# Rescheduling of the two-layer kernel: first-head fill and query take, timing of the first pair factors, and staging of the final projection's weight blocks over two raw buffers

A Trainium2 kernel in raw Bass, reviewed for correctness before it was run.

## The reference

~~~python
import jax, jax.numpy as jnp
from jax import lax
import numpy as np
D_MODEL = 1024
BATCH = 1
SEQ = 1024
DEPTH = 2
N_MIXERS = 2
EPS = 1e-6
A_HEADS = 8
A_HEAD_DIM = D_MODEL // A_HEADS
A_KEY_DIM = A_HEADS * A_HEAD_DIM
A_VAL_DIM = A_HEADS * A_HEAD_DIM
A_QKV_DIM = 2 * A_KEY_DIM + A_VAL_DIM
A_IN_DIM = A_QKV_DIM + A_VAL_DIM + 2 * A_HEADS
CONV_WIDTH = 4
CHUNK = 64
B_HEADS = 8
B_HEAD_DIM = D_MODEL // B_HEADS
B_WIDTH = B_HEADS * B_HEAD_DIM
B_IN_DIM = 4 * B_WIDTH
Q_BLOCK = 128
N_A_LAYERS = (DEPTH + 1) // 2
N_B_LAYERS = DEPTH // 2
kernel_name = 'hybrid_gated_deltanet_stick_breaking'
def rmsnorm(x, w):
    xf = x.astype(jnp.float32)
    y = xf * lax.rsqrt(jnp.mean(xf * xf, axis=-1, keepdims=True) + EPS) * w.astype(jnp.float32)
    return y.astype(x.dtype)
def l2norm(x):
    xf = x.astype(jnp.float32)
    return xf * lax.rsqrt(jnp.sum(xf * xf, axis=-1, keepdims=True) + EPS)
def causal_depthwise_conv(x, w):
    K, C = w.shape
    return lax.conv_general_dilated(
        x, w[:, None, :].astype(x.dtype), window_strides=(1,), padding=[(K - 1, 0)],
        dimension_numbers=('NWC', 'WIO', 'NWC'), feature_group_count=C)
def chunk_gated_delta_rule(q, k, v, g, beta):
    Bsz, T, H, Dk = q.shape
    Dv = v.shape[-1]
    N = T // CHUNK
    def to_chunks(a):
        a = a.reshape((Bsz, N, CHUNK, H) + a.shape[3:])
        return jnp.moveaxis(a, 3, 2)
    q, k, v, g, beta = map(to_chunks, (q, k, v, g, beta))
    g = jnp.cumsum(g, axis=-1)
    idx = jnp.arange(CHUNK)
    causal = idx[:, None] >= idx[None, :]
    strict = idx[:, None] > idx[None, :]
    decay = jnp.exp(jnp.where(causal, g[..., :, None] - g[..., None, :], -jnp.inf))
    kb = k * beta[..., None]
    vb = v * beta[..., None]
    lower = jnp.where(strict, jnp.einsum('bnhik,bnhjk->bnhij', kb, k) * decay, 0.0)
    tri = lower + jnp.eye(CHUNK, dtype=jnp.float32)
    rhs = jnp.concatenate([vb, kb * jnp.exp(g)[..., None]], axis=-1)
    sol = lax.linalg.triangular_solve(tri, rhs, left_side=True, lower=True)
    u = sol[..., :Dv]
    w = sol[..., Dv:]
    attn_intra = jnp.einsum('bnhik,bnhjk->bnhij', q, k) * decay
    q_g = q * jnp.exp(g)[..., None]
    k_tail = k * jnp.exp(g[..., -1:] - g)[..., None]
    g_last = jnp.exp(g[..., -1])
    xs = tuple(jnp.moveaxis(a, 1, 0) for a in (u, w, attn_intra, q_g, k_tail, g_last))
    def step(S, inp):
        u_i, w_i, a_i, qg_i, kt_i, gl_i = inp
        v_new = u_i - jnp.einsum('bhck,bhkv->bhcv', w_i, S)
        o_i = jnp.einsum('bhck,bhkv->bhcv', qg_i, S) + jnp.einsum('bhij,bhjv->bhiv', a_i, v_new)
        S = S * gl_i[..., None, None] + jnp.einsum('bhck,bhcv->bhkv', kt_i, v_new)
        return S, o_i
    S0 = jnp.zeros((Bsz, H, Dk, Dv), jnp.float32)
    _, o = lax.scan(step, S0, xs)
    return o.transpose(1, 0, 3, 2, 4).reshape(Bsz, T, H, Dv)
def gated_deltanet_branch(h, w_in, conv_w, a_log, dt_bias, o_norm, w_out):
    Bsz, T, _ = h.shape
    proj = h @ w_in
    qkv, z, b_logit, a_logit = jnp.split(
        proj, [A_QKV_DIM, A_QKV_DIM + A_VAL_DIM, A_QKV_DIM + A_VAL_DIM + A_HEADS], axis=-1)
    qkv = jax.nn.silu(causal_depthwise_conv(qkv, conv_w))
    q, k, v = jnp.split(qkv, [A_KEY_DIM, 2 * A_KEY_DIM], axis=-1)
    q = l2norm(q.reshape(Bsz, T, A_HEADS, A_HEAD_DIM)) * (A_HEAD_DIM ** -0.5)
    k = l2norm(k.reshape(Bsz, T, A_HEADS, A_HEAD_DIM))
    v = v.reshape(Bsz, T, A_HEADS, A_HEAD_DIM).astype(jnp.float32)
    beta = jax.nn.sigmoid(b_logit.astype(jnp.float32))
    g = -jnp.exp(a_log.astype(jnp.float32)) * jax.nn.softplus(
        a_logit.astype(jnp.float32) + dt_bias.astype(jnp.float32))
    o = chunk_gated_delta_rule(q, k, v, g, beta)
    o = rmsnorm(o, o_norm) * jax.nn.silu(z.reshape(Bsz, T, A_HEADS, A_HEAD_DIM).astype(jnp.float32))
    return o.reshape(Bsz, T, A_VAL_DIM).astype(h.dtype) @ w_out
def stick_breaking_branch(h, w_in, w_out):
    Bsz, T, _ = h.shape
    proj = h @ w_in
    q, k, v, gate = jnp.split(proj, 4, axis=-1)
    def heads(t):
        return t.reshape(Bsz, T, B_HEADS, B_HEAD_DIM).transpose(0, 2, 1, 3)
    q, k, v = heads(q), heads(k), heads(v)
    nb = T // Q_BLOCK
    q_blocks = q.reshape(Bsz, B_HEADS, nb, Q_BLOCK, B_HEAD_DIM).transpose(2, 0, 1, 3, 4)
    key_pos = jnp.arange(T)
    scale = B_HEAD_DIM ** -0.5
    def block(args):
        q_blk, start = args
        qpos = start + jnp.arange(Q_BLOCK)
        mask = key_pos[None, :] < qpos[:, None]
        z = jnp.einsum('bhqd,bhsd->bhqs', q_blk, k).astype(jnp.float32) * scale
        log_1m = jnp.where(mask, jax.nn.log_sigmoid(-z), 0.0)
        tail = lax.cumsum(log_1m, axis=3, reverse=True) - log_1m
        A = jnp.where(mask, jnp.exp(jax.nn.log_sigmoid(z) + tail), 0.0)
        return jnp.einsum('bhqs,bhsd->bhqd', A.astype(v.dtype), v)
    o = lax.map(block, (q_blocks, jnp.arange(nb) * Q_BLOCK))
    o = o.transpose(1, 0, 3, 2, 4).reshape(Bsz, T, B_WIDTH)
    return (o * jax.nn.silu(gate)) @ w_out
def setup_inputs(seed: int = 0) -> dict:
    key = jax.random.key(seed)
    ks = jax.random.split(key, 14)
    f32 = jnp.float32
    x = jax.random.normal(ks[0], (BATCH, SEQ, D_MODEL), f32)
    norm_w = 1.0 + 0.02 * jax.random.normal(ks[1], (DEPTH, D_MODEL), f32)
    a_w_in = jax.random.normal(ks[2], (N_A_LAYERS, D_MODEL, A_IN_DIM), f32) * D_MODEL ** -0.5
    a_conv_w = jax.random.normal(ks[3], (N_A_LAYERS, CONV_WIDTH, A_QKV_DIM), f32) * CONV_WIDTH ** -0.5
    a_a_log = jnp.log(jax.random.uniform(ks[4], (N_A_LAYERS, A_HEADS), f32, 1.0, 16.0))
    dt = jnp.exp(jax.random.uniform(ks[5], (N_A_LAYERS, A_HEADS), f32, np.log(1e-3), np.log(1e-1)))
    a_dt_bias = dt + jnp.log(-jnp.expm1(-dt))
    a_o_norm = 1.0 + 0.02 * jax.random.normal(ks[6], (N_A_LAYERS, A_HEAD_DIM), f32)
    a_w_out = jax.random.normal(ks[7], (N_A_LAYERS, A_VAL_DIM, D_MODEL), f32) * A_VAL_DIM ** -0.5
    b_w_in = jax.random.normal(ks[8], (N_B_LAYERS, D_MODEL, B_IN_DIM), f32) * D_MODEL ** -0.5
    b_w_out = jax.random.normal(ks[9], (N_B_LAYERS, B_WIDTH, D_MODEL), f32) * B_WIDTH ** -0.5
    final_norm_w = 1.0 + 0.02 * jax.random.normal(ks[10], (D_MODEL,), f32)
    return {'x': x, 'norm_w': norm_w, 'a_w_in': a_w_in, 'a_conv_w': a_conv_w, 'a_a_log': a_a_log,
            'a_dt_bias': a_dt_bias, 'a_o_norm': a_o_norm, 'a_w_out': a_w_out,
            'b_w_in': b_w_in, 'b_w_out': b_w_out, 'final_norm_w': final_norm_w}
def reference(x, norm_w, a_w_in, a_conv_w, a_a_log, a_dt_bias, a_o_norm, a_w_out, b_w_in, b_w_out, final_norm_w):
    h = x
    for i in range(DEPTH):
        u = rmsnorm(h, norm_w[i])
        j = i // N_MIXERS
        if i % N_MIXERS == 0:
            h = h + gated_deltanet_branch(u, a_w_in[j], a_conv_w[j], a_a_log[j], a_dt_bias[j],
                                          a_o_norm[j], a_w_out[j])
        else:
            h = h + stick_breaking_branch(u, b_w_in[j], b_w_out[j])
    return rmsnorm(h, final_norm_w)
_drawn_inputs = setup_inputs
def setup_inputs(seed=0):
    import zlib
    import numpy as np
    out = dict(_drawn_inputs(seed))
    spreads = {}
    factors = {}
    for name, (base, spread) in spreads.items():
        noise = np.random.default_rng([zlib.crc32(name.encode()), seed]).standard_normal(out[name].shape)
        drawn = base * np.exp(spread * noise) if base else spread * noise
        out[name] = __import__('jax').numpy.asarray(drawn.astype(out[name].dtype))
    for name, factor in factors.items():
        out[name] = (out[name] * factor).astype(out[name].dtype)
    return out
~~~

## The kernel before

This version passed the check below.

Parts that the change does not touch are left out, as marked.

~~~python
from contextlib import ExitStack
from math import log
import concourse.bass as bass
from concourse import mybir
ALU = mybir.AluOpType
ACT = mybir.ActivationFunctionType
F32 = mybir.dt.float32
F32R = mybir.dt.float32r
P = 128
D = 1024
T = 1024
KB = D // P
NC = T // P
H = 8
HALF = 512
MMS = 3 * KB
EPS = 1e-6
SMALL = 16
BLOCKS = P // SMALL
FIRST_LEVEL = 4
LEVELS = 4
SIDE = P // 2
BIG = 1e30
LN_EXP = "natural_log_exp_and_others"
SLOTS = 3 * NC
ROWS_AT = 7
LEVEL_AT = (None, 14, 17, 20)
TAPS_AT = {0: (8, 9), 1: (10, 11), 13: (0,), 14: (1, 2), 16: (3,), 17: (4, 5), 19: (6, 7)}
SLOT_FILL = (6, 9, 10, 8, 2, 8, 10, 11, 11, 11, 11, 11, 10, 8, 6, 6, 8, 6, 6, 8, 6, 6, 6, 8)
FILL_6 = (6, 9, 10, 8, 2, 8, 10, 9, 9, 9, 8, 8) + (6,) * 7 + (8, 6, 6, 6, 3)
FILL_7 = (10,) + (9,) * 23
HI_AT, LO_AT = (16, 4), (17, 13)
LO_AT_LAST = 5
EARLY = 6
HOME = 5
LATE_AT = {(6, 18): (6, 0), (7, 5): (6, 1), (7, 17): (7, 0)}
STEP_FILL = ((12, 23), (10, 15), (9, 13), (8, 11), (0, 15), (0, 12), (0, 2), (15, 23))
FIRST_FILL = 6
ORDER = ("p1", "p6", "p2", "p7", "p5", "p4", "p3")
SECOND_BANK = ("p6", "p7", "p4")
STARTS = ("p1", "p6", "p5")
BY_ACT, BY_DVE = ("p1", "p2"), ("p6", "p7", "p5", "p4", "p3")
PAIRS = 2 * H
RING = 4
class Signal:
    def __init__(self, handle, per, credit=0):
        self.handle, self.per, self.credit = handle, per, credit
    def wait(self, eng, rnd, n):
        eng.wait_ge(self.handle, (rnd + self.credit) * self.per + n)
def build(nc, x, norm_w, a_w_in, a_conv_w, a_a_log, a_dt_bias, a_o_norm, a_w_out,
          b_w_in, b_w_out, final_norm_w, out):
    V, A, G, PE = nc.vector, nc.scalar, nc.gpsimd, nc.tensor
    resid = nc.dram_tensor("resid", (2, KB, P, T), F32).ap()
    o_rows = nc.dram_tensor("o_rows", (EARLY, P, 2, T), F32).ap()
    b_rows = nc.dram_tensor("b_rows", (H - 1, P, 2, T), F32).ap()
# ... lines 56 to 61 left out
    with ExitStack() as ctx:
        def sb(name, shape, dt=F32, stack=ctx):
            return stack.enter_context(nc.sbuf_tensor(name, shape, dt))
        def sem(name):
            return ctx.enter_context(nc.semaphore(name))
        psum = ctx.enter_context(nc.psum_tensor("psum", [P, 8, HALF], F32))
# ... lines 68 to 89 left out
        NORM_COL, ONORM_COL = 96, 120
# ... lines 91 to 246 left out
        INV_MM = 3 * LEVELS - 3
        INV_EV = 3 * LEVELS - 4
# ... lines 249 to 285 left out
        engines = 5
        def arrive(eng):
            eng.drain().then_inc(phase, 1)
        def all_arrived(eng, n):
            eng.wait_ge(phase, engines * n)
        B_COLS = (0, D, 3 * D, 2 * D)
        SEQ = ["gate"] + [(part, h) for h in range(2) for part in "qkv"]
        for t in range(H):
            SEQ += [("z", t)] + ([(part, t + 2) for part in "qkv"] if t + 2 < H else [])
        SEQ += [("early", cb) for cb in range(KB)] + [("last", i) for i in range(2)]
        TAIL = [("out", cb) for cb in range(KB)] + [("again", cb) for cb in range(2, KB)]
        SEQ += TAIL
        NUMBER = {key: n for n, key in enumerate(SEQ)}
        FIRST, FREED = {}, {}
        n_groups = 0
        for key in SEQ:
            FIRST[key] = n_groups
            n_groups += 8 if key[0] == "last" else 1 if key in TAIL[2:-1] else 2
            FREED[key] = n_groups
        FREED["last", 0] -= 4
        FREED["out", 0] += 1
        LAST_GROUP = FIRST["last", 0]
        def heads_of(key):
            return EARLY if key[0] == "early" else 2 if key[0] == "last" else KB
        def buffer(key):
            return (NUMBER[key] + (key in TAIL)) % 2
        def tiles(t, key):
            slot = buffer(key)
            if key[0] == "last":
                return t[:, slot].rearrange("p (k c) m -> p k (c m)", k=2)
            return t[:, slot, 0:heads_of(key)]
        def kept(t, cb):
            i = cb - 2
            return t[:, i // 2, i % 2 * 2:i % 2 * 2 + 2, :].rearrange("p b (c m) -> p (b c) m", m=P)
        def is_kept(key):
            return key in TAIL[2:]
        def raw_tiles(key):
            return w_raw_b[:, key[1] % 2] if is_kept(key) else tiles(w_raw, key)
        def hi_tiles(key):
            return kept(t_hi, key[1]) if is_kept(key) else tiles(w_hi, key)
        def lo_tiles(key):
            return kept(t_lo, key[1]) if is_kept(key) else tiles(w_lo, key)
        def load_w(eng, key, src):
            n = NUMBER[key]
            if key in TAIL[2:4]:
                eng.wait_ge(s_lo, FACTORS)
            elif n >= 2:
                eng.wait_ge(lo_done, n - 1)
            eng.dma_start(raw_tiles(key), src).then_inc(w_in[n % 2], 16)
        def split_hi(key):
            n = NUMBER[key]
            A.wait_ge(w_in[n % 2], (n // 2 + 1) * 16)
            if key in (("out", 0), ("out", 1)):
                A.wait_ge(pair_ready, FACTORS - (key == ("out", 0)))
            elif is_kept(key):
                A.wait_ge(pair_ready, FACTORS)
            elif n >= 2:
                A.wait_ge(proj_ready, FREED[SEQ[n - 2]])
            A.activation(hi_tiles(key), raw_tiles(key), ACT.Copy).then_inc(hi_done, 1)
        def split_lo(key):
            G.wait_ge(hi_done, NUMBER[key] + 1)
            G.tensor_tensor(lo_tiles(key), raw_tiles(key), hi_tiles(key).bitcast(F32),
                            ALU.subtract).then_inc(lo_done, 1)
        def after_next(key):
            return SEQ[NUMBER[key] + 2]
        BY_K = ("gate", ("early", 0), ("out", 0))
        def products(key, first, last):
            n, by_k, ks = NUMBER[key], key in BY_K, heads_of(key)
            for m in range(first, last):
                if by_k:
# ... lines 356 to 358 left out
                if m == 0:
                    PE.wait_ge(lo_done, n + 1)
                if k == 0 and part == 0 and n > 0:
                    PE.wait_ge(proj_taken, FIRST[key] + half - 1)
                if key == ("out", 0) and k == 0 and part == 0:
                    PE.wait_ge(pair_dve, 5 * (PAIRS - 1) - half)
                if key == "gate" and half == 0 and part == 0:
                    PE.wait_ge(u_lo_done, k + 1)
# ... lines 367 to 380 left out
        def last_group(i):
            half, cb, key = i // KB, i % KB, ("last", i % KB // 4)
            PE.wait_ge(lo_done, NUMBER[key] + 1)
            PE.wait_ge(proj_taken, LAST_GROUP + i - 1)
            PE.wait_ge(ol_lo, 3 + half)
# ... lines 386 to 392 left out
        GROUP = 3 * KB // 2
        PAIR = 7 * GROUP
        FACTORS = 4 + 7 * (PAIRS - 1)
# ... lines 396 to 421 left out
        def factor_hi(f):
            if f < 4:
                A.wait_ge(pair_in[0], 32)
                A.wait_ge(proj_ready, LAST_GROUP + KB + (f // 2 + 1) * KB // 2)
            else:
                p, name = (f - 4) // 7 + 1, ORDER[(f - 4) % 7]
                if name in ("p5", "p6", "p7", "p3"):
                    A.wait_ge(s_made, 4 * p - 3 + ("p5", "p6", "p7", "p3").index(name))
                A.wait_ge(pair_in[p % 2], 32 * (p // 2 + 1))
                A.wait_ge(pair_ready, 3 if f < 6 else 4 if f < 8 else f - RING + 1)
            A.activation(ring(w_hi, f), left(f), ACT.Copy).then_inc(s_hi, 1)
        def factor_sums(p):
            raw = raw_of(p)
            G.wait_ge(pair_in[p % 2], 32 * (p // 2 + 1))
            if p > 1:
                G.wait_ge(s_lo, first_of(p) - 2)
# ... lines 438 to 447 left out
        LO_DVE = [(name, j) for name in ("p1", "p2", "b12", "p3", "p6") for j in range(KB // 2)]
        LO_POOL = [(name, j) for name in ("p5", "p7", "p4") for j in range(KB // 2)]
        HALF_KB = KB // 2
        T_ORDER = [("p5", j) for j in range(HALF_KB)] + [(name, j) for j in range(HALF_KB) for name in ("p7", "p6", "p4")]
        HI_ORDER = [(name, j) for name in ("p1", "p2") for j in range(HALF_KB)] + \
# ... lines 453 to 472 left out
        def pair_products(p, first, last):
            for m in range(first, last):
# ... lines 475 to 491 left out
                mm = PE.matmul(pair_bank(p, name), ring((w_hi, w_hi, w_lo)[part], f)[:, j],
                               right(*((u_hi, t_hi), (u_lo, t_lo), (u_hi, t_hi))[part], name, j),
                               start=name in STARTS and j == 0 and part == 0, stop=j == KB // 2 - 1 and part == 2,
                               skip_group_check=name not in STARTS)
                if j == KB // 2 - 1 and part == 2:
                    mm.then_inc(pair_ready, 1)
# ... lines 498 to 506 left out
        def tail_group(key):
            PE.wait_ge(lo_done, NUMBER["out", key[1]] + 1)
            PE.wait_ge(proj_taken, FIRST["out", 0] + (1, 3)[key[1] - 2] if key in TAIL[2:4] else FIRST[key] - 1)
            tail_products(key, FIRST[key], half_range(int(key[0] == "again")), range(KB)).then_inc(proj_ready, 1)
        SECOND_BANKS = (3, 5)
        OUT_AT = ((0, 1), (1, 3), (3, 5), (5, 6), (6, 7), (7, 7), (7, 7), (7, 7))
        SECOND_AT = {3: ((0, 2), (0, 0)), 4: ((2, 4), (0, 0)), 5: ((4, 6), (0, 1)), 6: ((6, 7), (1, 2)), 7: ((7, 7), (2, 4))}
        FIRST_HALVES = ((("out", 0), 1), (("out", 1), 1), (("out", 0), 0), (("out", 1), 0))
        def second_block(half, first, last):
            if first == 0 and last > 0:
                PE.wait_ge(lo_done, NUMBER["out", 1] + 1)
            for k in range(first, last):
                for part in range(3):
                    mm = PE.matmul(psum[:, SECOND_BANKS[half]], (w_hi, w_hi, w_lo)[part][:, buffer(("out", 1)), k],
                                   (u_hi, u_lo, u_hi)[part][:, k, half_range(half)],
                                   start=k == 0 and part == 0, stop=k == KB - 1 and part == 2)
            if first < last == KB:
                mm.then_inc(proj_ready, 1)
        QUARTERS = [slice(HALF + i * 2 * P, HALF + (i + 1) * 2 * P) for i in range(2)]
        FIN_BEHIND = {TAIL[9 + n]: n for n in range(4)}
        def in_all(fill):
            return [sum(fill[:s + 1]) for s in range(len(fill))]
        FILLS = {-1: ([(part, 1) for part in "qkv"], 0, [n * 3 // 4 for n in in_all(SLOT_FILL)])}
        for t in range(H - 2):
            FILLS[t] = ([("z", t)] + [(part, t + 2) for part in "qkv"], 0, in_all(SLOT_FILL))
        ENDING = [("z", H - 2), ("z", H - 1)] + [("early", cb) for cb in range(KB)]
        FILLS[H - 2] = (ENDING, 0, in_all(FILL_6))
        FILLS[H - 1] = (ENDING, sum(FILL_6), [sum(FILL_6) + n for n in in_all(FILL_7)])
        assert FILLS[H - 1][2][-1] == sum(6 * heads_of(key) for key in ENDING)
        def fill_range(t, s):
            blocks, begin, ends = FILLS[t]
            return blocks, ends[s - 1] if s else begin, ends[s]
        PACKED_AFTER = 4
        def fill(t, s, skip=0, stop=None):
            blocks, first, last = fill_range(t, s)
            if stop is not None:
                last = min(last, first + stop)
            first = min(last, first + skip)
# ... lines 545 to 572 left out
        STEP_AT = [sum(sum(STEP_FILL, ())[:n]) for n in range(2 * NC + 1)]
# ... lines 574 to 580 left out
        Q_BLOCKS = list(range(NC - 1, -1, -1))
        GROUPS = [(s, g) for s in range(NC) for g in range((Q_BLOCKS[s] + 4) // 4)]
# ... lines 583 to 590 left out
        ACT_HOME = (2, 5)
# ... lines 592 to 595 left out
        FIN_BANKS = (2, 4, 6, 2, 4, 6, 0, 2)
        gate_bank = banks(2).rearrange("p (n c) -> p n c", n=NC)
        CONSTS_A = 11 + 3 * LEVELS
        GATE_RAW = 5
        @block.sync
        def _(sp):
# ... lines 602 to 662 left out
            def load_pair(p):
                if p == 0:
                    sp.wait_ge(lo_done, NUMBER["last", 1] + 1)
                elif p == 1:
                    sp.wait_ge(ub_lo_dve, 1)
                else:
                    sp.wait_ge(s_lo, first_of(p - 1))
                h = p // 2
                for i, col in enumerate(((0, D), (3 * D, 2 * D))[p % 2]):
                    sp.dma_start(raw_of(p)[:, i], wb_v[:, :, col + h * P:col + (h + 1) * P]).then_inc(pair_in[p % 2], 16)
            def store_b(h, part_no):
                half = 1 - part_no
# ... lines 675 to 688 left out
            for h in range(H - 1):
                for part_no in range(2):
                    if h < H - 2:
                        load_pair(2 * h + 4 + part_no)
                    else:
                        sp.wait_ge(s_lo, first_of(PAIRS - 1))
                        load_w(sp, ("out", part_no), wbo_v[:, :, part_no * P:(part_no + 1) * P])
                    if (h, part_no) != (H - 2, 1):
                        store_b(h, part_no)
            sp.wait_ge(pair_ready, place(PAIRS - 1, "p5") + 1)
            for k in range(HALF_KB):
                load_b(k)
            sp.wait_ge(pair_ready, FACTORS)
            for k in range(HALF_KB, H - 2):
                load_b(k)
            store_b(H - 2, 1)
            load_b(H - 2)
            for key in TAIL[2:4]:
                load_w(sp, key, wbo_v[:, :, key[1] * P:(key[1] + 1) * P])
            arrive(sp)
            sc_ready.wait(sp, H - 1, NC)
            for k in (0, 1):
                sp.dma_start(xT(k), resid[1, k]).then_inc(x_in[k], 16)
            all_arrived(sp, 2)
            for k in range(2, KB):
                sp.dma_start(xT(k), resid[1, k]).then_inc(x_in[k], 16)
            for key in TAIL[4:KB]:
                load_w(sp, key, wbo_v[:, :, key[1] * P:(key[1] + 1) * P])
                if key == TAIL[5]:
                    sp.dma_start(fin_w[:, :], final_norm_w.rearrange("(a n) -> a n", a=1).broadcast_to((P, D))
                                 ).then_inc(fin_in, 16)
            for n in range(NC):
                sp.wait_ge(fin_done, n + 1)
                sp.dma_start(out_v[n], fin_o[:, n % 4]).then_inc(out_done[n % 4], 16)
            for i in range(4):
                sp.wait_ge(out_done[i], 16 * (NC // 4))
        @block.gpsimd
        def _(pool):
            def select(view, base, channel, pattern, op, fill, n):
                pool.wait_ge(consts, n)
                G.affine_select(out=view, in_=view, compare_op=op, fill=fill, base=base,
                                pattern=pattern, channel_multiplier=channel).then_inc(consts, 1)
            G.memset(ident[:, :], 0.0).then_inc(consts, 1)
# ... lines 732 to 814 left out
            split_lo(("v", 0))
            pool.wait_ge(gate_dve, GATE_RAW + 1)
            for n in range(2):
                decay_sums(0, n)
# ... lines 819 to 860 left out
            def scale_gate(h):
                p = 2 * h + 1
                if h == 0:
                    pool.wait_ge(nrs_done, 2)
                pool.wait_ge(pair_act, 2 * p + 4)
                pool.wait_ge(pair_dve, 5 * p)
# ... lines 867 to 882 left out
        def _(act):
# ... lines 884 to 888 left out
            def input_hi(name, j):
# ... lines 890 to 899 left out
                else:
                    act.wait_ge(t_made, T_ORDER.index((name, j)) + 1)
                    if name == "p4":
                        src = b12[:, j]
                        act.wait_ge(pair_ready, 4)
                A.activation(dst, src, ACT.Copy, scale=scale).then_inc(ub_hi, 1)
            def scaled_b12(j):
                A.activation(b12[:, j], xT(j)[:, half_range(1)], ACT.Copy,
# ... lines 908 to 923 left out
            def inverse_rms(rnd):
                act.wait_ge(nsum_ready, rnd + 1)
                A.activation(rsb[:, :], banks(2), ACT.Ln, bias=eps_d[:, 0:1], scale=1.0 / D).then_inc(nln_done, 1)
                act.wait_ge(nln_done, rnd + 1)
                A.activation(rsb[:, :], rsb[:, :], ACT.Exp, scale=-0.5).then_inc(nrs_done, 1)
            def output_upper(h, part_no):
                t = half_range(1 - part_no)
# ... lines 931 to 953 left out
            act.wait_ge(logit_done, 1)
            A.activation(gtmp[:, 0], logits[:, :, 0:H], ACT.Exp, scale=-1.0).then_inc(gate_act, 1)
            act.wait_ge(row_in, 32)
            A.activation(row_a[:, 2], row_a[:, 0], ACT.Exp).then_inc(gate_act, 1)
            act.wait_ge(gate_dve, 3)
            A.activation(gtmp[:, 2], gtmp[:, 1], ACT.Abs).then_inc(gate_act, 1)
            act.wait_ge(gate_act, 3)
            A.activation(gtmp[:, 2], gtmp[:, 2], ACT.Exp, scale=-1.0).then_inc(gate_act, 1)
            act.wait_ge(gate_act, 4)
            A.activation(gtmp[:, 2], gtmp[:, 2], ACT.Ln, bias=1.0).then_inc(gate_act, 1)
            act.wait_ge(gate_dve, GATE_RAW)
            A.activation(g_parts[:, 0], graw[:, :, :], ACT.Copy).then_inc(graw_hi, 1)
            act.wait_ge(gate_pe, 4)
            gsum = [psum[:, 4, 64 * i:64 * i + 64].rearrange("p (h n) -> p h n", h=H) for i in range(3)]
            A.activation(gtmp[:, 0].rearrange("p n h -> p (n h)").rearrange("p (h n) -> p h n", h=H),
                         gsum[0], ACT.Exp).then_inc(gate_act, 1)
            A.activation(gates[:, :, 2, :], gsum[1], ACT.Exp).then_inc(gate_act, 1)
            A.activation(gates[:, :, 3, :], gsum[2], ACT.Exp).then_inc(gate_act, 1)
            def square_kq(h, n):
                if h > 0:
# ... lines 974 to 1032 left out
            def prepare(h, s):
# ... lines 1034 to 1054 left out
                for l in range(1, LEVELS):
# ... lines 1056 to 1072 left out
                    if s == LEVEL_AT[l]:
                        for g in range(2):
                            inv_mm[g].wait(act, h, 3 * l - 1)
                            A.activation(Xs[0:SIDE, g, :, 0:SIDE], corners(4 + 2 * g), ACT.Copy
                                         ).then_inc(inv_ev[g].handle, 1)
            split_hi(("v", 0))
            split_hi(("q", 1))
            for n in (1, 0):
                silu_conv(0, 1 - n)
                square_kq(0, n)
            split_hi(("k", 1))
            for t in range(-1, H):
                for s in range(SLOTS):
# ... lines 1086 to 1102 left out
                    if (t, s) in LATE_AT:
                        late_hi(*LATE_AT[t, s])
                    for key in blocks_ended(t, s):
                        if after_next(key)[0] != "out":
                            split_hi(after_next(key))
            norm_scale(H - 1, 1)
            late_hi(H - 1, 1)
            for i in range(2 * KB):
                half, cb = i // KB, i % KB
                if i == KB + HALF_KB - 1:
                    factor_hi(0)
                    factor_hi(1)
                if i == 2 * KB - 2:
                    factor_hi(2)
                    factor_hi(3)
                act.wait_ge(proj_taken, LAST_GROUP + i + 1)
                if half == 0:
                    input_hi("p1" if cb < HALF_KB else "p2", cb % HALF_KB)
                    b_square(cb)
                elif cb < HALF_KB:
                    scaled_b12(cb)
                    input_hi("b12", cb)
                    if cb > 0:
                        input_hi("p5", cb - 1)
                elif cb == HALF_KB:
                    input_hi("p5", HALF_KB - 1)
                    input_hi("p3", 0)
# ... lines 1130 to 1134 left out
            def take_pair(p, name):
# ... lines 1136 to 1138 left out
                if p >= 2:
                    if p % 2 == 0:
                        bqk_done.wait(act, p // 2 - 1, 4)
                    elif n == 1:
                        vt_ready.wait(act, p // 2 - 1, 2)
                    else:
# ... lines 1145 to 1194 left out
            def attend(h, follow):
                fill = Fill(None if not follow else lambda e: ended_pair(14 * h + 11 + e), GROUP)
                for s in range(NC):
                    if follow and s < NC - 1 or not follow and s != 1:
                        weights(h, s)
                    if s == 0:
                        ended_pair(14 * h + 10)
                    fill.to(STEP_AT[2 * s])
                    if not follow and s == 0:
                        output_upper(h - 1, 1)
                        split_hi(("out", 0))
                        weights(h, 1)
                    if s + 2 < NC:
                        softplus(h, s + 2)
                    elif follow:
                        softplus(h + 1, s + 2 - NC, s == NC - 2)
                    if not follow and s == 0:
                        split_hi(("out", 1))
                    fill.to(STEP_AT[2 * s + 1])
                    if s == 1:
                        gn_done.wait(act, h, 1)
                        bo_done.wait(act, h - 1, 2)
                        A.activation(b_g[:, :], b_raw[:, 2], ACT.Silu).then_inc(bg_done.handle, 1)
                        A.preload_act_table_set(LN_EXP)
                    if s == 0 and follow and h > 0:
                        output_upper(h - 1, 1)
                    if s == 5 and follow:
                        output_upper(h, 0)
                    if s in (4, 5) and not follow:
                        split_hi(("out", s - 2))
                    if s == 6 and not follow:
                        last_upper(0)
                fill.to(2 * PAIR - GROUP)
            softplus(0, 0)
            for f in range(6, 10):
                ended_pair(f)
            softplus(0, 1)
            for h in range(H - 1):
                attend(h, True)
            attend(H - 1, False)
            last_upper(1)
            arrive(act)
            all_arrived(act, 2)
            def inverse_rms_of_tokens(n):
                act.wait_ge(fin_ready, n + 1)
# ... lines 1240 to 1247 left out
                A.activation(fin_s[:, n, 1:2], fin_s[:, n, 1:2], ACT.Exp, scale=-0.5).then_inc(fin_rs, 1)
            for key in TAIL[4:KB]:
                split_hi(key)
            for n in range(NC):
                inverse_rms_of_tokens(n)
        @block.vector
        def _(dve):
# ... lines 1255 to 1343 left out
            V.tensor_tensor(logits[:, :, :], gate_bank[:, :, P - 2 * H:P],
                            rs_tok[:, :].unsqueeze(2).broadcast_to((P, NC, 2 * H)), ALU.mult
                            ).then_inc(logit_done, 1)
            dve.wait_ge(gate_act, 1)
            V.tensor_scalar(gtmp[:, 0], gtmp[:, 0], 1.0, None, ALU.add).then_inc(gate_dve, 1)
            dve.wait_ge(gate_dve, 1)
            V.reciprocal(gates[:, :, 0, :], by_head(gtmp[:, 0])).then_inc(gate_dve, 1)
            dve.wait_ge(logit_done, 1)
            dve.wait_ge(row_in, 32)
            V.tensor_tensor(gtmp[:, 1], logits[:, :, H:2 * H],
                            row_a[:, 1:2, :].broadcast_to((P, NC, H)), ALU.add).then_inc(gate_dve, 1)
            dve.wait_ge(gate_act, 5)
            V.scalar_tensor_tensor(out=gtmp[:, 3], in0=gtmp[:, 1], scalar=0.0, in1=gtmp[:, 2],
                                   op0=ALU.max, op1=ALU.add).then_inc(gate_dve, 1)
            dve.wait_ge(gate_dve, 4)
            V.scalar_tensor_tensor(out=graw[:, :, :], in0=by_head(gtmp[:, 3]), scalar=-1.0,
                                   in1=row_a[:, 2, :].unsqueeze(2).broadcast_to((P, H, NC)),
                                   op0=ALU.mult, op1=ALU.mult).then_inc(gate_dve, 1)
            dve.wait_ge(graw_hi, 1)
            dve.wait_ge(gate_dve, GATE_RAW)
            V.tensor_tensor(g_parts[:, 1], graw[:, :, :], g_parts[:, 0].bitcast(F32), ALU.subtract
                            ).then_inc(gate_dve, 1)
            dve.wait_ge(gate_act, 6)
            V.scalar_tensor_tensor(out=gates[:, :, 1, :],
                                   in0=gtmp[:, 0].rearrange("p n h -> p (n h)").rearrange("p (h n) -> p h n", h=H),
                                   scalar=-1.0, in1=gates[:, :, 0, :],
                                   op0=ALU.mult, op1=ALU.mult).then_inc(gate_dve, 1)
            def conv_tap(h, tap_no):
                s, w = tap_no // 4, tap_no % 4
                col = (3 * w + s) * H + h
                tap, by = raw[:, s % 2, w:w + T], cols[:, col:col + 1]
                if w == 0:
                    if h > 0:
                        if s == 2:
                            tok_ready.wait(dve, h - 1, 4)
                        else:
                            norm_done.wait(dve, h - 1, 2)
                            sq_ready.wait(dve, h - 1, 2)
                    dve.wait_ge(proj_taken, FIRST["qkv"[s], h] + 2)
                    V.tensor_scalar(conv[:, s], tap, by, None, ALU.mult).then_inc(convs.handle, 1)
                else:
                    convs.wait(dve, h, tap_no)
                    V.scalar_tensor_tensor(out=conv[:, s], in0=tap, scalar=by, in1=conv[:, s],
                                           op0=ALU.mult, op1=ALU.add).then_inc(convs.handle, 1)
            def take_a(key, half):
                part, h = key
                slot = 0 if part in "qv" or key == ("z", H - 1) else 1
# ... lines 1391 to 1394 left out
                        convs.wait(dve, 0, 8)
                    if part == "k" and h > 1:
                        silu_z.wait(dve, h - 2, 1)
                    if part == "v":
                        convs.wait(dve, h, 4)
                    if part == "z" and h < H - 1:
                        convs.wait(dve, h + 1, 8)
                    if part == "z" and h == H - 1:
                        convs.wait(dve, h, 12)
                dve.wait_ge(proj_ready, FIRST[key] + half + 1)
                V.tensor_tensor(raw[:, slot, 3 + half * HALF:3 + (half + 1) * HALF], psum[:, half],
                                rsb[:, half_range(half)], ALU.mult).then_inc(proj_taken, 1)
            def add_output(cb, group, first_late):
                half = (group - FIRST["early", 0]) % 2 if group < LAST_GROUP else (group - LAST_GROUP) // KB
                if cb >= HOME:
                    dve.wait_ge(late_in, first_late)
                dve.wait_ge(proj_ready, group + 1)
                V.tensor_tensor(xT(cb)[:, half_range(half)], psum[:, group % 2], xT(cb)[:, half_range(half)], ALU.add
                                ).then_inc(proj_taken, 1)
            def take(key, half):
                if key[0] == "early":
                    add_output(key[1], FIRST[key] + half, 16 * (KB - HOME))
                else:
                    take_a(key, half)
            def late_lo(t, half, n):
                dve.wait_ge(ol_hi, n)
# ... lines 1421 to 1466 left out
            def gram(h, half):
# ... lines 1468 to 1470 left out
                for i in range(4):
                    n = 4 * half + i
                    L = V.scalar_tensor_tensor(out=dec[:, n, :], in0=psum[:, (6, 4)[half], i * P:(i + 1) * P],
# ... lines 1474 to 1548 left out
            V.tensor_reduce(own_col[:, :], ident[:, :].rearrange("p (b c) -> p c b", b=BLOCKS),
                            axis=mybir.AxisListType.X, op=ALU.add).then_inc(small_const, 1)
            dve.wait_ge(small_const, 1)
            dve.wait_ge(consts, CONSTS_A)
            dve.wait_ge(gate_dve, 7)
            dve.wait_ge(gate_act, 8)
            dve.wait_ge(nrs_done, 1)
            def square_lo(h, n):
                sq_hi_done.wait(dve, h, turn_of(h, n) + 1)
                V.tensor_tensor(sq_lo[n][:, :], sq_kq[n], sq_hi[:, n].bitcast(F32), ALU.subtract
                                ).then_inc(sq_lo_done.handle, 1)
            for part_no, part in enumerate("qkv"):
                for half in range(2):
                    take_a((part, 0), half)
                if part != "v":
                    for tap_no in range(4 * part_no, 4 * part_no + 4):
                        conv_tap(0, tap_no)
                if part == "k":
                    square_lo(0, 1)
            square_lo(0, 0)
            for t in range(-1, H):
                for s in range(SLOTS):
                    if t >= 0:
                        recur(t, s)
                    if s == 0 and t >= 1:
                        copy_o(t - 1, 1)
# ... lines 1575 to 1664 left out
            def last_lower(part_no):
                t = half_range(1 - part_no)
                dve.wait_ge(u_hi_done, KB + part_no + 1)
                V.tensor_tensor(u_lo[:, H - 1, t], o_raw[:, H - 1, t], u_hi[:, H - 1, t].bitcast(F32),
                                ALU.subtract).then_inc(u_lo_done, 1)
            def attend(h, follow):
                fill = Fill(None if not follow else lambda e: ended_pair(14 * h + 11 + e), GROUP)
                if not follow:
# ... lines 1673 to 1734 left out
            dve.wait_ge(res_out, 16 * (KB - HOME + KB))
            dve.wait_ge(nrs_done, 2)
            for part in (slice(0, 2 * P), slice(2 * P, T)):
                scale_qk(0, part)
# ... lines 1739 to 1789 left out
        def _(pe):
# ... lines 1791 to 1799 left out
            def rms_to_tokens(rnd):
                pe.wait_ge(nrs_done, rnd + 1)
                for n in range(NC):
                    mm = PE.matmul(psum[:, 5, n:n + 1], rsb[:, n * P:(n + 1) * P], ident[:, 0:1],
# ... lines 1804 to 1837 left out
            pe.wait_ge(consts, CONSTS_A)
            pe.wait_ge(gate_dve, GATE_RAW)
            pe.wait_ge(rst_done, 1)
            flat_g = flat(graw[:, :, :])
            pe.wait_ge(gate_dve, GATE_RAW + 1)
            pe.wait_ge(masks_done, 2)
            for i, m in enumerate((upto, after, ones)):
# ... lines 1845 to 1905 left out
            def prepare(h, s, t):
# ... lines 1907 to 1935 left out
                if s == 4:
                    norm_done.wait(pe, h, 2)
                    for half in range(2):
                        if half == 1:
                            dec_ready.wait(pe, h, 3)
                        for src, bk in ((kT, (6, 4)[half]), (qT, (7, 5)[half])):
                            for i in range(4):
                                n = 4 * half + i
                                mm = PE.matmul(psum[:, bk, i * P:(i + 1) * P], kT[:, c, n, :], src[:, c, n, :],
                                               start=True, stop=True)
                            mm.then_inc(gram_ready.handle, 1)
                if s in (12, 22):
                    half = 0 if s == 12 else 1
                    gram_done.wait(pe, h, 4)
                    silu_v.wait(pe, h, 1)
                    for n, src in enumerate((flat(kT[:, c]), conv[:, 2])):
                        for i in range(4):
                            blk = 4 * half + i
                            mm = PE.transpose(psum[:, ((5, 7), (4, 6))[half][n], i * P:(i + 1) * P],
                                              src[:, blk * P:(blk + 1) * P], ident[:, :])
                        mm.then_inc(tok_ready.handle, 1)
                if s == LEVEL_AT[LEVELS - 1] - 1:
# ... lines 1958 to 1972 left out
                                oln_done.wait(pe, h - 1, 1)
                        for g in range(2):
                            inv_ev[g].wait(pe, h, min(3 * l, INV_EV))
                            for i in range(4):
                                rows = changed_rows(l)
                                mm = PE.matmul(psum[0:rows, 5 + 2 * g, i * SIDE:(i + 1) * SIDE], inv[0:SIDE, g, i, 0:rows],
                                               Xs[0:SIDE, g, i, 0:SIDE], start=True, stop=True)
                            mm.then_inc(inv_mm[g].handle, 1)
            for t in range(-1, H):
                for s in range(SLOTS):
                    if s == 0 and t == H - 1:
                        sum_squares_o(t - 1, 1)
                    if t >= 0:
                        recur(t, s)
                    if t + 1 < H:
                        prepare(t + 1, s, t)
                    done = 0
                    if t + 1 < H and s + 1 in LEVEL_AT[1:LEVELS - 1]:
                        done = PACKED_AFTER
                        fill(t, s, 0, done)
                        turn(t + 1, s)
                    if s == 13 and t >= 0:
                        if t + 1 < H:
                            tok_done.wait(pe, t + 1, 1)
                        sum_squares_o(t, 0)
                    fill(t, s, done)
            sum_squares_o(H - 1, 1)
            for i in range(2 * KB):
                last_group(i)
# ... lines 2002 to 2025 left out
            def transpose_a(h, s, g):
                if (s, g) not in GROUPS:
                    return
                i, n = GROUPS.index((s, g)), group_size(s, g)
# ... lines 2030 to 2049 left out
            def transpose_v(h, half):
# ... lines 2051 to 2060 left out
                mm.then_inc(vt_ready.handle, 1)
            def attend(h, follow):
                fill = Fill(None if not follow else lambda m: project(h + 1, m, m + 1), 1)
                for s in range(NC):
# ... lines 2065 to 2132 left out
_INS = ["x", "norm_w", "a_w_in", "a_conv_w", "a_a_log", "a_dt_bias", "a_o_norm", "a_w_out",
        "b_w_in", "b_w_out", "final_norm_w"]
def kernel(**inputs):
# ... lines 2136 to 2140 left out
    for name in _INS:
        a = np.ascontiguousarray(inputs[name])
        arrays[f"in_{name}"] = a
        args.append(nc.dram_tensor(f"in_{name}", a.shape, mybir.dt.from_np(a.dtype), kind="ExternalInput").ap())
    out = nc.dram_tensor("out", inputs["x"].shape, F32, kind="ExternalOutput").ap()
# ... lines 2146 to 2149 left out
~~~

## The change

The change removes idle time at three seams of the kernel. At the start, the vector engine evacuates head 0's query projection before the last gate product. The matmul fill of the first pass gets its own table, `FILL_FIRST`, whose slot 0 runs before `prepare`. At the seam between the layers, two weight factors are rounded one step later. At the end, output weight blocks 4 and 5 are prefetched into `w_raw` during the last attention head, on the `pair_in` semaphores that are idle by then, so only blocks 6 and 7 load after the barrier.

~~~diff
--- before.py
+++ after.py
@@ -26,8 +26,9 @@
 ROWS_AT = 7
 LEVEL_AT = (None, 14, 17, 20)
 TAPS_AT = {0: (8, 9), 1: (10, 11), 13: (0,), 14: (1, 2), 16: (3,), 17: (4, 5), 19: (6, 7)}
 SLOT_FILL = (6, 9, 10, 8, 2, 8, 10, 11, 11, 11, 11, 11, 10, 8, 6, 6, 8, 6, 6, 8, 6, 6, 6, 8)
+FILL_FIRST = (8, 8, 8, 7, 3, 7, 8, 9, 9, 9, 9, 8, 6, 5) + (4,) * 10
 FILL_6 = (6, 9, 10, 8, 2, 8, 10, 9, 9, 9, 8, 8) + (6,) * 7 + (8, 6, 6, 6, 3)
 FILL_7 = (10,) + (9,) * 23
 HI_AT, LO_AT = (16, 4), (17, 13)
 LO_AT_LAST = 5
@@ -319,23 +320,33 @@
             return t[:, i // 2, i % 2 * 2:i % 2 * 2 + 2, :].rearrange("p b (c m) -> p (b c) m", m=P)
         def is_kept(key):
             return key in TAIL[2:]
         def raw_tiles(key):
-            return w_raw_b[:, key[1] % 2] if is_kept(key) else tiles(w_raw, key)
+            return (w_raw, w_raw_b)[key[1] // 2 % 2][:, key[1] % 2] if is_kept(key) else tiles(w_raw, key)
         def hi_tiles(key):
             return kept(t_hi, key[1]) if is_kept(key) else tiles(w_hi, key)
         def lo_tiles(key):
             return kept(t_lo, key[1]) if is_kept(key) else tiles(w_lo, key)
+        def arrival(key):
+            n = NUMBER[key]
+            if key in TAIL[4:6]:
+                return pair_in[key[1] % 2], 32 * (PAIRS // 2) + 16
+            return w_in[n % 2], (n // 2 + (0 if key in TAIL[6:KB] else 1)) * 16
         def load_w(eng, key, src):
             n = NUMBER[key]
             if key in TAIL[2:4]:
                 eng.wait_ge(s_lo, FACTORS)
+            elif key in TAIL[4:6]:
+                eng.wait_ge(lo_done, NUMBER["out", 1] + 1)
+            elif key in TAIL[6:KB]:
+                eng.wait_ge(lo_done, NUMBER["out", 3] + 1)
             elif n >= 2:
                 eng.wait_ge(lo_done, n - 1)
-            eng.dma_start(raw_tiles(key), src).then_inc(w_in[n % 2], 16)
+            arrived, _ = arrival(key)
+            eng.dma_start(raw_tiles(key), src).then_inc(arrived, 16)
         def split_hi(key):
             n = NUMBER[key]
-            A.wait_ge(w_in[n % 2], (n // 2 + 1) * 16)
+            A.wait_ge(*arrival(key))
             if key in (("out", 0), ("out", 1)):
                 A.wait_ge(pair_ready, FACTORS - (key == ("out", 0)))
             elif is_kept(key):
                 A.wait_ge(pair_ready, FACTORS)
@@ -525,9 +536,9 @@
         QUARTERS = [slice(HALF + i * 2 * P, HALF + (i + 1) * 2 * P) for i in range(2)]
         FIN_BEHIND = {TAIL[9 + n]: n for n in range(4)}
         def in_all(fill):
             return [sum(fill[:s + 1]) for s in range(len(fill))]
-        FILLS = {-1: ([(part, 1) for part in "qkv"], 0, [n * 3 // 4 for n in in_all(SLOT_FILL)])}
+        FILLS = {-1: ([(part, 1) for part in "qkv"], 0, in_all(FILL_FIRST))}
         for t in range(H - 2):
             FILLS[t] = ([("z", t)] + [(part, t + 2) for part in "qkv"], 0, in_all(SLOT_FILL))
         ENDING = [("z", H - 2), ("z", H - 1)] + [("early", cb) for cb in range(KB)]
         FILLS[H - 2] = (ENDING, 0, in_all(FILL_6))
@@ -702,20 +713,20 @@
             for k in range(HALF_KB, H - 2):
                 load_b(k)
             store_b(H - 2, 1)
             load_b(H - 2)
-            for key in TAIL[2:4]:
+            for key in TAIL[2:6]:
                 load_w(sp, key, wbo_v[:, :, key[1] * P:(key[1] + 1) * P])
             arrive(sp)
             sc_ready.wait(sp, H - 1, NC)
             for k in (0, 1):
                 sp.dma_start(xT(k), resid[1, k]).then_inc(x_in[k], 16)
             all_arrived(sp, 2)
             for k in range(2, KB):
                 sp.dma_start(xT(k), resid[1, k]).then_inc(x_in[k], 16)
-            for key in TAIL[4:KB]:
+            for key in TAIL[6:KB]:
                 load_w(sp, key, wbo_v[:, :, key[1] * P:(key[1] + 1) * P])
-                if key == TAIL[5]:
+                if key == TAIL[6]:
                     sp.dma_start(fin_w[:, :], final_norm_w.rearrange("(a n) -> a n", a=1).broadcast_to((P, D))
                                  ).then_inc(fin_in, 16)
             for n in range(NC):
                 sp.wait_ge(fin_done, n + 1)
@@ -1111,9 +1122,9 @@
                 half, cb = i // KB, i % KB
                 if i == KB + HALF_KB - 1:
                     factor_hi(0)
                     factor_hi(1)
-                if i == 2 * KB - 2:
+                if i == 2 * KB - 1:
                     factor_hi(2)
                     factor_hi(3)
                 act.wait_ge(proj_taken, LAST_GROUP + i + 1)
                 if half == 0:
@@ -1219,12 +1230,13 @@
                     if s == 0 and follow and h > 0:
                         output_upper(h - 1, 1)
                     if s == 5 and follow:
                         output_upper(h, 0)
-                    if s in (4, 5) and not follow:
-                        split_hi(("out", s - 2))
                     if s == 6 and not follow:
                         last_upper(0)
+                        split_hi(("out", 2))
+                    if s == NC - 1 and not follow:
+                        split_hi(("out", 3))
                 fill.to(2 * PAIR - GROUP)
             softplus(0, 0)
             for f in range(6, 10):
                 ended_pair(f)
@@ -1362,13 +1374,8 @@
             dve.wait_ge(graw_hi, 1)
             dve.wait_ge(gate_dve, GATE_RAW)
             V.tensor_tensor(g_parts[:, 1], graw[:, :, :], g_parts[:, 0].bitcast(F32), ALU.subtract
                             ).then_inc(gate_dve, 1)
-            dve.wait_ge(gate_act, 6)
-            V.scalar_tensor_tensor(out=gates[:, :, 1, :],
-                                   in0=gtmp[:, 0].rearrange("p n h -> p (n h)").rearrange("p (h n) -> p h n", h=H),
-                                   scalar=-1.0, in1=gates[:, :, 0, :],
-                                   op0=ALU.mult, op1=ALU.mult).then_inc(gate_dve, 1)
             def conv_tap(h, tap_no):
                 s, w = tap_no // 4, tap_no % 4
                 col = (3 * w + s) * H + h
                 tap, by = raw[:, s % 2, w:w + T], cols[:, col:col + 1]
@@ -1403,8 +1410,16 @@
                         convs.wait(dve, h, 12)
                 dve.wait_ge(proj_ready, FIRST[key] + half + 1)
                 V.tensor_tensor(raw[:, slot, 3 + half * HALF:3 + (half + 1) * HALF], psum[:, half],
                                 rsb[:, half_range(half)], ALU.mult).then_inc(proj_taken, 1)
+            dve.wait_ge(nrs_done, 1)
+            for half in range(2):
+                take_a(("q", 0), half)
+            dve.wait_ge(gate_act, 6)
+            V.scalar_tensor_tensor(out=gates[:, :, 1, :],
+                                   in0=gtmp[:, 0].rearrange("p n h -> p (n h)").rearrange("p (h n) -> p h n", h=H),
+                                   scalar=-1.0, in1=gates[:, :, 0, :],
+                                   op0=ALU.mult, op1=ALU.mult).then_inc(gate_dve, 1)
             def add_output(cb, group, first_late):
                 half = (group - FIRST["early", 0]) % 2 if group < LAST_GROUP else (group - LAST_GROUP) // KB
                 if cb >= HOME:
                     dve.wait_ge(late_in, first_late)
@@ -1557,10 +1572,11 @@
                 sq_hi_done.wait(dve, h, turn_of(h, n) + 1)
                 V.tensor_tensor(sq_lo[n][:, :], sq_kq[n], sq_hi[:, n].bitcast(F32), ALU.subtract
                                 ).then_inc(sq_lo_done.handle, 1)
             for part_no, part in enumerate("qkv"):
-                for half in range(2):
-                    take_a((part, 0), half)
+                if part != "q":
+                    for half in range(2):
+                        take_a((part, 0), half)
                 if part != "v":
                     for tap_no in range(4 * part_no, 4 * part_no + 4):
                         conv_tap(0, tap_no)
                 if part == "k":
@@ -1981,13 +1997,16 @@
             for t in range(-1, H):
                 for s in range(SLOTS):
                     if s == 0 and t == H - 1:
                         sum_squares_o(t - 1, 1)
+                    done = 0
+                    if (t, s) == (-1, 0):
+                        done = FILL_FIRST[0]
+                        fill(t, s)
                     if t >= 0:
                         recur(t, s)
                     if t + 1 < H:
                         prepare(t + 1, s, t)
-                    done = 0
                     if t + 1 < H and s + 1 in LEVEL_AT[1:LEVELS - 1]:
                         done = PACKED_AFTER
                         fill(t, s, 0, done)
                         turn(t + 1, s)
~~~

## The check

The check is the build for the chip, then a run in the instruction-level simulator with its race detector on. The run must end, and the outputs must be finite and agree with the reference within bounds. The ways it can end:

A. it passes
B. a data race: two accesses to the same memory (SBUF, PSUM or DRAM) that nothing orders, a PSUM bank conflict among them
C. a semaphore race: a wait that different increments can meet, or an increment or clear that is not ordered with a wait and can change what the wait sees
D. deadlock or hang: instructions wait on each other for ever, whether the build finds the cycle, the simulator stops, or the run times out
E. NaN or inf turns up in an output or on the way
F. wrong values: finite, but they differ from the reference by more than the check allows
G. a read of memory that was never written or still holds another tile's data, or an access out of bounds
H. the build refuses the kernel: no space, an operand or instruction that the hardware rules do not allow, or a check of the builder such as low-precision accumulation
I. the chip stops the program with an error

## The review, before the run

**Arrival counts.** `SEQ` numbers `("out", 0)` as 43, so out 2 to out 7 are 45 to 50.
- Loads 1, 3, …, 45 give `w_in[1]` 23 increments, or 368. This is what out 2 waits for.
- Out 4 (47) now skips `w_in`, so out 6 (49) is the 24th. `(49 // 2 + 0) * 16` = 384 is right.
- On `w_in[0]`, out 3 (46) is the 24th and out 7 (50) the 25th. `50 // 2 * 16` = 400 is right.
- Each `pair_in` takes eight pairs at 32, or 256, then 16 more. `32 * (PAIRS // 2) + 16` = 272 is right.

**Semaphore reuse.** Out 2 and out 4 can be in flight together. The Trainium skill's page "DMA: Bandwidth & Descriptors" warns that two such DMAs on one semaphore can pass a wait early, and the separate `pair_in` avoids that. The old waits for 256 are finished by then: SP has passed `s_lo >= FACTORS` and `lo_done >= 45` before issuing out 4. Out 6 follows `lo_done >= 47`, after out 2's wait on `w_in[1]`.

**Raw buffers.** `key[1] // 2 % 2` puts out 2/3 in `w_raw_b`, out 4/5 in `w_raw` and out 6/7 in `w_raw_b`.
- `w_raw` held out 0 and out 1. `lo_done >= NUMBER["out", 1] + 1` follows both engines' reads, because `split_lo` waits on `hi_done`.
- `w_raw_b` is reused only after `lo_done` passes out 3.
- `split_lo` calls the same `raw_tiles`, so both readers agree.
- An alias of `w_raw` by a final-phase buffer is not visible and would be the main danger here.

**SP order.** SP now waits for `lo_done` 45 before `arrive(sp)`. That needs only the two splits at `s == 0` of the last `attend`, which do not depend on SP's arrival.

**Later splits of out 2 and 3.** `hi_done` keeps the order 0, 1, 2, 3. `tail_group` needs all heads' lower half, so it comes after `last_upper(1)`, which follows both splits. Pool may sit in `split_lo` longer. Its visible contribution to the last head, `scale_gate`, is needed by `s == 1`.

**Factors 2 and 3.** Their wait is `LAST_GROUP + 16`, and PE's group 15 needs only `proj_taken` at `LAST_GROUP + 14`. A cycle would appear if `input_hi("p4", …)`, which waits `pair_ready` 4, ran inside iteration 14. The left-out lines appear to place only `p3` there, with `p4` after the loop.

**`FILL_FIRST`.** It has 24 entries. The first fourteen sum to 104 and ten fours give 144, which is 3 × 48. Half-block ends fall in slots 2, 6, 9, 12, 17 and 23.
- Query taps finish in slot 16, before value half 0 is taken in slot 17 (`convs.wait(dve, h, 4)`).
- Key taps start in slot 17, after the key take in slot 12.
- The `(q, 1)` take in slot 2 follows value taps 8 to 11 in slots 0 and 1.
- Slot 12 is a new place for a block end. PE there first waits for `gram_done` 4 and `silu_v`. Grams must precede the rows at slot 7, and the value convolution ends in slot 1, so no cycle is likely.

**Slot 0 hoist.** The early `fill(t, s)` does eight products and the later call skips eight, so none repeats. It needs `lo_done` 5 and `proj_taken` 7. DVE's value take waits on the scalar engine's squares, not on `prepare(0, 0)`.

**Query take.** `nrs_done` is now awaited explicitly and `proj_taken` order is unchanged. The sixth `gate_dve` increment, which PE's gate sums need, still precedes it. The seventh now follows query products, so a PE wait for 7 ahead of them would hang; none is visible. Key's take still follows `gate_act` 8, so PE cannot pass the value blocks and reach bank 4 again before the gate exponentials have read it.

Shapes, dtypes and numerics are unchanged. The least trusted place is the moved query take together with the slot 0 hoist, because the Pool and PE prologues are partly left out.

A 0.80, B 0.06, C 0.02, D 0.08, E 0.005, F 0.015, G 0.01, H 0.005, I 0.005.

Forecast: A

## The result

The version passed the check. It also gave the right result on a Trainium2 chip.

## An earlier try

An earlier version of this change failed with a semaphore race:

~~~text
SemaphoreRace: Activation (I-3343) waits for semaphore $113 w_in1 >= 368, which can be met by SP (I-336) (incremented it to 368) and also by SP (I-340) (incremented it to 384): on hardware the wait may pass after either.
~~~

From that version to this one:

~~~diff
--- before.py
+++ after.py
@@ -320,32 +320,38 @@
             return t[:, i // 2, i % 2 * 2:i % 2 * 2 + 2, :].rearrange("p b (c m) -> p (b c) m", m=P)
         def is_kept(key):
             return key in TAIL[2:]
         def raw_tiles(key):
             return (w_raw, w_raw_b)[key[1] // 2 % 2][:, key[1] % 2] if is_kept(key) else tiles(w_raw, key)
         def hi_tiles(key):
             return kept(t_hi, key[1]) if is_kept(key) else tiles(w_hi, key)
         def lo_tiles(key):
             return kept(t_lo, key[1]) if is_kept(key) else tiles(w_lo, key)
+        def arrival(key):
+            n = NUMBER[key]
+            if key in TAIL[4:6]:
+                return pair_in[key[1] % 2], 32 * (PAIRS // 2) + 16
+            return w_in[n % 2], (n // 2 + (0 if key in TAIL[6:KB] else 1)) * 16
         def load_w(eng, key, src):
             n = NUMBER[key]
             if key in TAIL[2:4]:
                 eng.wait_ge(s_lo, FACTORS)
             elif key in TAIL[4:6]:
                 eng.wait_ge(lo_done, NUMBER["out", 1] + 1)
             elif key in TAIL[6:KB]:
                 eng.wait_ge(lo_done, NUMBER["out", 3] + 1)
             elif n >= 2:
                 eng.wait_ge(lo_done, n - 1)
-            eng.dma_start(raw_tiles(key), src).then_inc(w_in[n % 2], 16)
+            arrived, _ = arrival(key)
+            eng.dma_start(raw_tiles(key), src).then_inc(arrived, 16)
         def split_hi(key):
             n = NUMBER[key]
-            A.wait_ge(w_in[n % 2], (n // 2 + 1) * 16)
+            A.wait_ge(*arrival(key))
             if key in (("out", 0), ("out", 1)):
                 A.wait_ge(pair_ready, FACTORS - (key == ("out", 0)))
             elif is_kept(key):
                 A.wait_ge(pair_ready, FACTORS)
             elif n >= 2:
                 A.wait_ge(proj_ready, FREED[SEQ[n - 2]])
             A.activation(hi_tiles(key), raw_tiles(key), ACT.Copy).then_inc(hi_done, 1)
         def split_lo(key):
             G.wait_ge(hi_done, NUMBER[key] + 1)
~~~

## Which parts matter

Each of these was run through the same check:

- the change without its part at lines 328 to 337 (from `def load_w(eng, key, src):`) of the kernel before: passed the check
- the change without its part at lines 1366 to 1407 (from `dve.wait_ge(gate_act, 6)`) of the kernel before: deadlocked ("DeadlockException: Deadlock detected! / simulate(): machine quiescent with 72 timeline(s) still parked — deadlock: /   core 0 I-1210: parked on SemWait { wait: SyncWait { sync_type: semaphore, id: 116, ant_name: Some("proj_ready"), wait_mode: sem_ge_imm, wait_value: Some(6), wait_reg: None }, receive_overhead_ns: 8 }")

## Why

**The shared arrival count, decided by the earlier try.** `("out", 0)` is number 43, so out 2 is 45 and out 4 is 47. Both are odd, and the earlier try let both increment `w_in[1]`. Out 2 is the 23rd increment, 368. Out 4 is the 24th, 384.

The scalar engine reaches `split_hi(("out", 2))` only at `s == 6` of the last `attend`. SP may issue out 4 once `lo_done` reaches `NUMBER["out", 1] + 1`, which needs only the splits at `s == 0`. Both loads could therefore be in flight at that wait, and the tool named increments to 368 and to 384 as able to meet `w_in1 >= 368`.

`arrival` moves out 4 and out 5 to `pair_in`. Each `pair_in` ends its eight pairs at 256, and the new wait is for 272. No waiter for 256 is left by then: SP has passed `eng.wait_ge(s_lo, FACTORS)` for out 2 before it issues out 4.

**The shifted counts.** Out 4 and out 5 no longer count on `w_in`, so out 6 is increment 24 (384) and out 7 increment 25 (400). `(0 if key in TAIL[6:KB] else 1)` gives exactly these. The old formula would ask for 400 and 416, which would never come; not run.

**The part left out at `load_w`.** With the old lines everything counts on `w_in` again, and out 4 waits for `lo_done` 46, that is, for out 2's low part. That comes after the scalar engine's wait for 368, so the increment to 384 cannot be early. The variant passed. The part is not needed for correctness by itself. What failed was the early issue together with the shared semaphore.

**Raw buffers.** Out 4 and out 5 go to `w_raw` behind `lo_done` 45, which follows both engines' reads of out 0 and out 1. Out 6 and out 7 go to `w_raw_b` behind `lo_done` 47, after out 2 and out 3 are split.

**The query take.** The addition after `take_a` and the condition `if part != "q":` belong together. The run without the first part kept the second, so head 0's query was never taken.

In vector-engine code order, `conv_tap(0, 0)` comes before the key takes and waits for `proj_taken` 4. Only the two gate groups had been taken; this is inferred from the group counts, as that code is left out. On the tensor engine, the key's first group follows the query groups and waits for `proj_taken` 3. So `proj_ready` stops at 4.

The scalar engine's `split_hi(("q", 1))` waits for `FREED` of the key block, 6. That fits the parked wait in the report, which names no engine. The vector engine's second key take also waits for 6, but lies behind the stuck tap.

This deadlock shows that the takes are needed. It does not test moving them ahead of `dve.wait_ge(gate_act, 6)`. The run of the whole change passed with that order: the sixth `gate_dve` increment, on which the gate sums depend, still comes earlier, and no wait for the seventh is visible ahead of the query products. Only the seventh moved behind the takes.

**The fill.** `FILL_FIRST` sums to 144, three blocks of 48 products. The hoisted call issues eight and sets `done` to eight, so the later `fill(t, s, done)` issues none in that slot.

**Factors 2 and 3.** Their wait is for all sixteen last groups. The tensor engine's group 15 needs `proj_taken` only up to `LAST_GROUP` + 14, which does not wait on these factors in the lines printed.

No run isolates `FILL_FIRST`, the hoist, the factor move or the later splits of out 2 and out 3. For these only the passing runs that hold them all together speak.

## On a chip

This version also gave the right result on a Trainium2 chip, but a right result does not show every order of DMA completions. The Trainium skill's page "DMA: Bandwidth & Descriptors" says that up to 16 engines finish independently and that two DMAs in flight on one semaphore can pass a wait early, so the earlier try could have come out right on a chip and still held the fault. Here the separate `pair_in` counts remove that case by the code itself.

## The review in hindsight

The forecast was right. The deciding step was under "Semaphore reuse": out 2 and out 4 can be in flight together, and the separate `pair_in` avoids an early pass of the wait. That is the fault of the earlier try, found from the numbers 45 and 47 and the new `lo_done` wait. The counts 368, 384, 400 and 272 follow from the code. The tool text of the earlier try confirms 368 as out 2's wait and shows the next increment of `w_in[1]` reaching 384, there by out 4 instead of out 6.

The review gave least trust to the moved query take and the slot 0 hoist, because the prologues are partly left out. The passing run agrees with its reading that no tensor-engine wait for the seventh `gate_dve` increment stands ahead of the query products. The deadlock of the variant does not justify the doubt, since there the takes were missing rather than moved.

There is no real flaw in the steps. The alias of `w_raw` that it left open was closed only by the passing run.

## What to carry to other kernels

When a load is issued earlier, list which other loads on the same semaphore can then be in flight at each wait. If a later one can meet an earlier wait, give it another semaphore, on which no earlier wait is still open, or hold its issue back until that wait has passed; both forms passed here. After moving loads off a semaphore, recount the later waits on it. When a take or a copy moves from a loop to another place, check that it still happens exactly once, because a missing `proj_taken` increment stops the engines that count it.
